# A change to a kernel

A Trainium2 kernel in Tile. Each change is traced through the code before it is run; then its result is given, and at the end why.

## The inputs

From the reference program:

~~~python
D_MODEL = 1024
BATCH = 1
SEQ = 512
DEPTH = 1
SB_HEADS = 8
SB_HEAD_DIM = 64
SB_WIDTH = SB_HEADS * SB_HEAD_DIM
Q_BLOCK = 128
RW_HEADS = 8
RW_HEAD_DIM = 64
RW_WIDTH = RW_HEADS * RW_HEAD_DIM
DECAY_LORA = 64
ICLR_LORA = 64
GATE_LORA = 128
GN_EPS = 64e-5
D_FF = 4 * D_MODEL
PLE_DIM = 256
NORM_EPS = 1e-6
SB_COLS = 3 * SB_WIDTH
RW_COLS = 3 * RW_WIDTH + DECAY_LORA + ICLR_LORA + GATE_LORA
GATE_COLS = 2 * D_MODEL
IN_COLS = SB_COLS + RW_COLS + GATE_COLS
kernel_name = "hybrid_stickbreak_rwkv7_gated_block"
_drawn_inputs = setup_inputs
def setup_inputs(seed: int = 0) -> dict:
    key = jax.random.key(seed)
    ks = jax.random.split(key, 26)
    nrm = lambda k, shape, fan_in: jax.random.normal(k, shape, jnp.float32) * (fan_in ** -0.5)
    gain = lambda k, shape: 1.0 + 0.02 * jax.random.normal(k, shape, jnp.float32)
    L = DEPTH
    return {
        "x": jax.random.normal(ks[0], (BATCH, SEQ, D_MODEL), jnp.float32),
        "p": jax.random.normal(ks[1], (DEPTH, BATCH, SEQ, PLE_DIM), jnp.float32),
        "attn_norm_g": gain(ks[2], (L, D_MODEL)),
        "w_in": nrm(ks[3], (L, D_MODEL, IN_COLS), D_MODEL),
        "shift_mu": jax.random.uniform(ks[4], (L, RW_COLS), jnp.float32, 0.0, 1.0),
        "decay_w0": jax.random.uniform(ks[5], (L, RW_WIDTH), jnp.float32, -3.0, 1.0),
        "decay_w2": 0.5 * nrm(ks[6], (L, DECAY_LORA, RW_WIDTH), DECAY_LORA),
        "iclr_a0": 0.1 * jax.random.normal(ks[7], (L, RW_WIDTH), jnp.float32),
        "iclr_a2": 0.5 * nrm(ks[8], (L, ICLR_LORA, RW_WIDTH), ICLR_LORA),
        "gate_g2": nrm(ks[9], (L, GATE_LORA, RW_WIDTH), GATE_LORA),
        "k_k": 0.85 + 0.02 * jax.random.normal(ks[10], (L, RW_WIDTH), jnp.float32),
        "k_a": gain(ks[11], (L, RW_WIDTH)),
        "r_k": 0.1 * jax.random.normal(ks[12], (L, RW_HEADS, RW_HEAD_DIM), jnp.float32),
        "ln_x_w": gain(ks[13], (L, RW_WIDTH)),
        "ln_x_b": 0.01 * jax.random.normal(ks[14], (L, RW_WIDTH), jnp.float32),
        "w_up_sb": nrm(ks[15], (L, SB_WIDTH, D_MODEL), SB_WIDTH),
        "w_up_rw": nrm(ks[16], (L, RW_WIDTH, D_MODEL), RW_WIDTH),
        "w_out": nrm(ks[17], (L, D_MODEL, D_MODEL), D_MODEL),
        "mlp_norm_g": gain(ks[18], (L, D_MODEL)),
        "w_ff1": nrm(ks[19], (L, D_MODEL, D_FF), D_MODEL),
        "w_ff2": nrm(ks[20], (L, D_FF, D_MODEL), D_FF),
        "ple_norm_g": gain(ks[21], (L, D_MODEL)),
        "w_ple_gate": nrm(ks[22], (L, D_MODEL, D_MODEL), D_MODEL),
        "w_ple_proj": nrm(ks[23], (L, PLE_DIM, D_MODEL), PLE_DIM),
        "final_norm_g": gain(ks[24], (D_MODEL,)),
    }
def setup_inputs(seed=0):
    import zlib
    import numpy as np
    out = dict(_drawn_inputs(seed))
    spreads = {}
    factors = {'attn_norm_g': 4.111,
     'decay_w2': 4.08,
     'iclr_a0': 4.384,
     'k_k': 200.0,
     'k_a': 8.0,
     'ln_x_w': 200.0,
     'ln_x_b': 200.0,
     'mlp_norm_g': 23.814,
     'ple_norm_g': 200.0,
     'final_norm_g': 23.02,
     'p': 16.207,
     'w_ple_gate': 34.358,
     'w_ple_proj': 16.116}
    for name, (base, spread) in spreads.items():
        noise = np.random.default_rng([zlib.crc32(name.encode()), seed]).standard_normal(out[name].shape)
        drawn = base * np.exp(spread * noise) if base else spread * noise
        out[name] = __import__('jax').numpy.asarray(drawn.astype(out[name].dtype))
    for name, factor in factors.items():
        out[name] = (out[name] * factor).astype(out[name].dtype)
    return out
~~~

## The kernel

This version passes the check below. Parts that the changes do not touch are left out, as marked.

~~~python
from contextlib import ExitStack, nullcontext
from itertools import cycle, islice
import numpy as np
import concourse.bass as bass
import concourse.tile as tile
from concourse import mybir
from concourse._compat import with_exitstack
F32 = mybir.dt.float32
F32R = mybir.dt.float32r
BF16 = mybir.dt.bfloat16
AF = mybir.ActivationFunctionType
ALU = mybir.AluOpType
PSUM = bass.MemoryType.PSUM
DRAM = bass.MemoryType.DRAM
P = 128
T = 512
D = 1024
KT = D // P
HP = 4
C = 64
NC = T // C
CP = NC // 2
# ... lines 23 to 27 left out
for _name, _w in (("attn_g", 8), ("mlp_g", 8), ("ple_g", 8), ("final_g", 8), ("mu", 14), ("w0", 4), ("a0", 4),
# ... lines 29 to 32 left out
U_PLE, U_QKV, U_RW, U_GSB, U_GRW, U_UPSB, U_UPRW, U_OUT, U_FF1, U_FF2, U_GATE = range(11)
UNITS = {U_PLE: 2, U_QKV: 12, U_RW: 14, U_GSB: 8, U_GRW: 8, U_UPSB: 4, U_UPRW: 4, U_OUT: 8, U_FF1: 32, U_FF2: 32, U_GATE: 8}
UBASE = {}
_n = 0
for _u, _w in UNITS.items():
    UBASE[_u] = _n
# ... lines 39 to 41 left out
def make_consts():
# ... lines 43 to 47 left out
    parts[K_ONE] = np.full((P, P), 1.0 / D)
# ... lines 49 to 58 left out
    parts[K_CAUS] = np.where(i[:, None] >= i[None, :], -1e30, 0.0)
    off, n = {}, 0
    for k in sorted(parts):
        off[k] = n
        n += parts[k].shape[1]
    return np.ascontiguousarray(np.concatenate([parts[k] for k in sorted(parts)], 1).astype(np.float32)), off
CONSTS, COFF = make_consts()
NCONST = COFF[K_BO]
PADX = 504
PAD = 180
@with_exitstack
def tile_block(ctx: ExitStack, tc: tile.TileContext, xT, xt, pT, wts, lora, cols_d, gfin_d, consts_d, out, dbg=None):
    nc = tc.nc
    act, dve, pool, pe, sync = nc.scalar, nc.vector, nc.gpsimd, nc.tensor, nc.sync
    HALVES = (slice(0, 64), slice(64, 128))
    def r32(ap):
        return ap.bitcast(F32)
# ... lines 76 to 82 stand in the diff
    cst = const.tile([P, NCONST], F32, name="cst")
    cols = const.tile([P, NCOLS], F32, name="cols")
    bones = const.tile([P, P], F32R, name="bones")
    omm = const.tile([P, 14], F32, name="omm")
    const.tile([P, PAD], F32, name="pad")
    lora_w = const.tile([P, 1024], F32, name="lora_w")
    w2a2, g2 = lora_w[:, 0:512], lora_w[:, 512:1024]
    def cc(k, w):
        return cst[:, COFF[k]:COFF[k] + w]
    ident, onesd = cc(K_ID, P), cc(K_ONE, P)
    def col(name, i):
        return cols[:, COLS[name] + i:COLS[name] + i + 1]
    LNEXP = "natural_log_exp_and_others"
    act.preload_act_table_set(LNEXP)
    seq = []
    for hp in range(HP):
        seq += [(U_QKV, hp), (U_QKV, 4 + hp), (U_QKV, 8 + hp)]
    seq += [(U_RW, 12), (U_RW, 13)]
    def mixes(hp):
        return [(U_RW, 4 + hp), (U_RW, hp), (U_RW, 8 + hp)]
    FILL = [mixes(1) + [(U_GSB, 0), (U_GSB, 1)], mixes(2) + [(U_GSB, 2), (U_GSB, 3)], mixes(3) + [(U_GSB, 4), (U_GSB, 5)],
            [(U_GSB, 6), (U_GSB, 7)] + [(U_GRW, m) for m in range(4)],
# ... lines 105 to 116 stand in the diff
    AHEAD = 3
    homes = {}
    sources = {}
    def unit(i):
        return wts[UBASE[seq[i][0]] + seq[i][1]]
    def load_to(n):
# ... lines 123 to 129 stand in the diff
        while state["i"] < min(n, len(seq)):
# ... lines 131 to 137 stand in the diff
                hi = wpool.tile([P, 1024], F32R, name="w_hi")
                lo = wpool.tile([P, 1024], F32R, name="w_lo")
            act.copy(out=hi, in_=raw)
            dve.tensor_tensor(out=lo, in0=raw, in1=r32(hi), op=ALU.subtract)
            ready.setdefault(seq[i], []).append((hi, lo))
    def weights(*u):
        assert seq[state["used"]] == u, (seq[state["used"]], u)
        state["used"] += 1
        fetch_to(state["used"])
        state["due"] = 3
        return ready[u].pop(0)
    def mm3(ps, w, base, rhs, k, first, last, t=slice(0, T)):
        hi, lo = w
        xh, xl = rhs
        wh, wl = hi[:, base + k * P:base + (k + 1) * P], lo[:, base + k * P:base + (k + 1) * P]
        pe.matmul(ps, wh, xh[:, k, t], start=first, stop=False)
        pe.matmul(ps, wh, xl[:, k, t], start=False, stop=False)
        pe.matmul(ps, wl, xh[:, k, t], start=False, stop=last)
        step()
    def step():
        state["due"] -= 1
        if state["due"] == 0:
            fetch_to(state["used"] + AHEAD - 1, 1)
    def rows3(ps, w, rhs, tt, k, first, last, cs=slice(0, 512)):
        xh, xl = (r[:, :, tt * P:(tt + 1) * P] for r in rhs)
        for j in range(2):
            wh, wl = (p_.rearrange("p (j f) -> p j f", j=2)[:, j, cs] for p_ in w)
            pe.matmul(ps, xh[:, k + j], wh, start=first and j == 0, stop=False, skip_group_check=True)
            pe.matmul(ps, xh[:, k + j], wl, start=False, stop=False, skip_group_check=True)
            pe.matmul(ps, xl[:, k + j], wh, start=False, stop=last and j == 1, skip_group_check=True)
            step()
    def product(ps, w, rhs, nk=KT, base=0, t=slice(0, T)):
        for k in range(nk):
            mm3(ps, w, base, rhs, k, k == 0, k == nk - 1, t)
    def product_steps(ps, w, rhs):
        for k in range(KT):
            mm3(ps, w, 0, rhs, k, k == 0, k == KT - 1)
            yield
    def split(hi, lo, src):
        act.copy(out=hi, in_=src)
        dve.tensor_tensor(out=lo, in0=src, in1=r32(hi), op=ALU.subtract)
    def sum_squares(pool_, src, k, ssum):
# ... lines 180 to 182 left out
        sq = pool_.tile([P, T], F32, name="sq", bufs=2)[:, 0:src.shape[-1]]
        act.activation(out=sq, in_=src, func=AF.Square)
        if k == 1:
            dve.scalar_tensor_tensor(out=ssum, in0=sq, scalar=NORM_EPS * D / P, in1=ssum, op0=ALU.add, op1=ALU.add)
        else:
            dve.tensor_tensor(out=ssum, in0=ssum, in1=sq, op=ALU.add)
    def root(r, n, v):
        vi, ri = v.bitcast(mybir.dt.int32), r.bitcast(mybir.dt.int32)
        dve.tensor_scalar(out=ri, in0=vi, scalar1=1, scalar2=None, op0=ALU.logical_shift_right)
        dve.tensor_scalar(out=ri, in0=ri, scalar1=-1.0, scalar2=float(0x5f3759df), op0=ALU.mult, op1=ALU.add)
        for _ in range(3):
            dve.tensor_tensor(out=n, in0=r, in1=r, op=ALU.mult)
            dve.scalar_tensor_tensor(out=n, in0=n, scalar=-0.5, in1=v, op0=ALU.mult, op1=ALU.mult)
            dve.scalar_tensor_tensor(out=r, in0=n, scalar=1.5, in1=r, op0=ALU.add, op1=ALU.mult)
    def rsqrt(r, nt, src):
# ... lines 198 to 201 left out
        dve.scalar_tensor_tensor(out=r, in0=nt, scalar=1.5, in1=r, op0=ALU.add, op1=ALU.mult)
        return square
    def rstd_of(pool_, ps, ssum, r=None):
        n = ssum.shape[-1]
        pe.matmul(ps, onesd, ssum, start=True, stop=True)
        if r is None:
            r = pool_.tile([P, T], F32, name="rstd", bufs=2)[:, 0:n]
        nt = pool_.tile([P, T], F32, name="nt", bufs=1)[:, 0:n]
        state["square"] = rsqrt(r, nt, ps)
# ... lines 211 to 215 left out
    pa = sP.enter_context(tc.tile_pool(name="pa", bufs=1))
    psm = ctx.enter_context(tc.tile_pool(name="psm", bufs=2, space=PSUM))
    with ExitStack() as sA:
        h_hi = pa.tile([P, KT, T], F32R, name="h_hi")
        h_lo = pa.tile([P, KT, T], F32R, name="h_lo")
        h = (h_hi, h_lo)
        rs = pa.tile([P, T], F32, name="rs")
        def drive(*parts):
            parts = [list(p_) for p_ in parts]
            todo = [[n, g_, 0] for n, g_ in parts if n]
            while todo:
                t = min(todo, key=lambda x: (x[2] + 0.5) / x[0])
                t[2] += 1
                if next(t[1], "end") == "end":
                    todo.remove(t)
        t12 = pa.tile([P, T], F32, name="t12")
        t13 = pa.tile([P, T], F32, name="t13")
        def mixed(i, dst):
            w = weights(U_RW, i)
            ps = psm.tile([P, T], F32, name="ps_m")
            yield from product_steps(ps, w, h)
            u = pa.tile([P, T], F32, name="u", tag="gg", bufs=2)
            dve.tensor_tensor(out=u, in0=ps, in1=rs, op=ALU.mult)
            act.activation(out=dst, in_=u, func=AF.Copy, scale=omm[:, i:i + 1])
            dve.scalar_tensor_tensor(out=dst[:, 1:T], in0=u[:, 0:T - 1], scalar=col("mu", i),
                                     in1=dst[:, 1:T], op0=ALU.mult, op1=ALU.add)
        mix = {}
        def mixed_unit(i):
            mix[i] = pa.tile([P, T], F32, name="mix", bufs=4)
# ... lines 245 to 250 left out
        with ExitStack() as s1:
            p1 = s1.enter_context(tc.tile_pool(name="p1", bufs=2))
# ... lines 253 to 255 left out
            ZB = [0, 512, 1024, 896]
# ... lines 257 to 261 left out
            for _ in range(12):
# ... lines 263 to 265 left out
            raws = [wpool.tile([P, 1024], F32, name="w_raw", bufs=2) for _ in range(2)]
            first_w = [[wpool.tile([P, 1024], F32R, name=n) for n in ("w_hi", "w_lo")] for _ in range(2)]
            xs_in = {}
            def first_weights(i, part):
                cs = slice(part * 512, part * 512 + 512)
                sync.dma_start(out=raws[i][:, cs], in_=unit(i)[:, cs])
                split(first_w[i][0][:, cs], first_w[i][1][:, cs], raws[i][:, cs])
            def first_x(k):
# ... lines 274 to 277 left out
                dve.scalar_tensor_tensor(out=h_lo[:, k, :], in0=xs_in[k][1], scalar=col("attn_g", k), in1=r32(h_hi[:, k, :]),
                                         op0=ALU.mult, op1=ALU.subtract)
# ... lines 280 to 286 left out
            for k in range(4, KT):
                first_x(k)
            loaded.extend(raws)
            state["i"] = 2
            for i in range(2):
                ready[seq[i]] = [tuple(first_w[i])]
            fetch_to(3)
            for k in range(KT):
                sum_squares(p1, xs_in[k][1], k, ssum)
            sync.dma_start(out=cst, in_=consts_d[:, 0:NCONST])
            first = p1.tile([P, 4 * P], F32, name="first", tag="sums", bufs=1)
            sync.dma_start(out=first, in_=consts_d[:, NCONST:NCONST + 4 * P])
            tri, neg = (p1.tile([P, P], F32R, name=n, bufs=1) for n in ("tri", "neg"))
            ident_b, caus_b = (p1.tile([P, P], BF16, name=n, bufs=1) for n in ("ident_b", "caus_b"))
            def c1(k):
                return first[:, COFF[k] - NCONST:COFF[k] - NCONST + P]
# ... lines 303 to 307 left out
            def projected(hp, i, ps):
                if i == 0:
# ... lines 310 to 313 left out
                    for hh, (sl, ot) in enumerate((HALVES, HALVES[::-1])):
                        act.copy(out=qq[hh][sl], in_=t[sl])
                        pool.tensor_copy(out=qq[hh][ot], in_=t[sl])
                        dve.tensor_tensor(out=ql[hh][sl], in0=t[sl], in1=r32(qq[hh][sl]), op=ALU.subtract)
                    heads[hp] = [qq, ql]
                elif i == 1:
                    t = p1.tile([P, T], F32, name="kT", tag="qkv", bufs=3)
                    dve.tensor_tensor(out=t, in0=ps, in1=rs, op=ALU.mult)
                    kk = [p1.tile([P, T], F32R, name=f"kk{hh}") for hh in range(2)]
                    for hh, (sl, ot) in enumerate((HALVES, HALVES[::-1])):
                        act.copy(out=kk[hh][sl], in_=t[sl])
                        dve.tensor_tensor(out=kk[hh][ot], in0=t[sl], in1=r32(kk[hh][sl]), op=ALU.subtract)
                    heads[hp].append(kk)
# ... lines 327 to 330 left out
            def token_major(hp, t):
                ps = psm.tile([P, T], F32, name="ps_m")
# ... lines 333 to 335 left out
                ps4 = ps.rearrange("p (j h d) -> p j h d", j=4, h=2)
                act.copy(out=vv[:, :, :, 0, :], in_=ps4)
                dve.tensor_tensor(out=vv[:, :, :, 1, :], in0=ps4, in1=r32(vv[:, :, :, 0, :]), op=ALU.subtract)
                heads[hp] += [vv, p1.tile([P, T], F32, name="oo", bufs=1)]
            def projections(hp, which=range(3)):
                for i in which:
                    w = weights(U_QKV, i * 4 + hp)
                    ps = psm.tile([P, T], F32, name="ps_m") if (hp, i) > (1, 0) else ps_z()
# ... lines 344 to 346 left out
            def z(zt, j, lo=0, n=None):
                b = 0 if j == 0 else (2 if j == 2 else 1)
                s = ZB[j] - BANKS[b][0] + lo
                n = ZN[j] - lo if n is None else n
                return zt[b][:, s:s + n]
            def scores(hp, hh, got):
                qq, ql, kk = heads[hp][:3]
# ... lines 354 to 358 left out
                for b, js in BLOCKS:
                    zt[b] = ps_z()
                    for j in js:
                        s = slice(j * P, (j + 1) * P)
                        pe.matmul(z(zt, j), kk[hh][:, s], qq[hh][:, j * P:T], start=j < 3, stop=False, skip_group_check=True)
                        pe.matmul(z(zt, j), kk[hh][:, s], ql[hh][:, j * P:T], start=False, stop=False, skip_group_check=True)
# ... lines 365 to 370 left out
                    dve.scalar_tensor_tensor(out=e, in0=zt[b][:, :n], scalar=0.0, in1=e, op0=ALU.max, op1=ALU.add)
                    split(sph[:, s:s + n], spl[:, s:s + n], e)
                    if b == 1:
                        sums = p1.tile([P, 512], F32, name="sums", bufs=1)
                        hi, lo = (p1.tile([P, 640], F32R, name=name) for name in ("sums_hi", "sums_lo"))
                        for to, i in ((0, 2), (256, 1)):
                            for part, d in ((sph, hi), (spl, lo)):
                                pool.tensor_copy(out=d[:, to:to + P], in_=part[:, ZB[i]:ZB[i] + P])
                        dve.tensor_tensor(out=sums[:, 0:P], in0=sp[:, ZB[2] + P:ZB[2] + 2 * P], in1=sp[:, ZB[3]:ZB[3] + P], op=ALU.add)
                        split(hi[:, P:2 * P], lo[:, P:2 * P], sums[:, 0:P])
                        for c, other in ((0, sp[:, ZB[2]:ZB[2] + P]), (P, sums[:, 0:P])):
                            dve.tensor_tensor(out=sums[:, 256 + c:384 + c], in0=sp[:, ZB[1] + P + c:ZB[1] + 2 * P + c], in1=other, op=ALU.add)
                        pool.tensor_copy(out=hi[:, 384:640], in_=sums[:, 256:512])
                        pool.tensor_tensor(out=lo[:, 384:640], in0=sums[:, 256:512], in1=r32(hi[:, 384:640]), op=ALU.subtract)
                        got["later"] = hi, lo
                    yield
            def attend(hp, hh, got):
# ... lines 388 to 393 left out
                def output(js):
                    for j in js:
                        for part in (wh, wl):
                            pe.matmul(ps_o[:, j * P:T], vv[:, j, hh, :, :].rearrange("p a d -> p (a d)"),
                                      part[:, ZB[j]:ZB[j] + ZN[j]], start=j == 2 and part is wh, stop=j == 0 and part is wl,
                                      skip_group_check=True)
                before = ()
                for b, js in BLOCKS:
                    s, n = BANKS[b]
                    for part in (sph, spl):
                        pe.matmul(zt[b][:, :n], tri, part[:, s:s + n], start=False, stop=False, skip_group_check=True)
                    j = js[0]
                    for part, later in zip((sph, spl), got["later"]):
                        after = (later[:, 256:640], later[:, 0:256], part[:, ZB[3]:ZB[3] + P])[j]
# ... lines 408 to 413 left out
                    before = js
# ... lines 415 to 423 left out
            pss = [psm.tile([P, T], F32, name="ps_m") for _ in range(2)]
# ... lines 425 to 443 left out
            def early():
                for hp in range(1, HP):
                    yield from projections(hp)
                yield from early_mixes()
# ... lines 448 to 467 left out
        with ExitStack() as s2:
            p2 = s2.enter_context(tc.tile_pool(name="p2", bufs=1))
# ... lines 470 to 473 left out
            with tc.issue_after(state["exp"].ins):
                load = act.preload_act_table_set("sigmoid_and_others")
# ... lines 476 to 486 left out
            NBIG, NMID = 9, 3
# ... lines 488 to 525 left out
            def fill(u, i):
# ... lines 527 to 530 left out
                if u == U_UPSB:
# ... lines 532 to 539 left out
                    for m in range(2):
                        ga = tmp()
# ... lines 542 to 551 left out
                ps = psm.tile([P, T], F32, name="ps_m")
# ... lines 553 to 561 left out
            def prepare(hp, got):
# ... lines 563 to 567 left out
                with tc.issue_after(state["load"].ins):
# ... lines 569 to 572 left out
                with tc.issue_after(state["load"].ins):
# ... lines 574 to 582 left out
                state["norm"] = rsqrt(rr, sq, rn)
# ... lines 584 to 602 left out
                dve.scalar_tensor_tensor(out=ke, in0=ke, scalar=1.0, in1=k_, op0=ALU.add, op1=ALU.mult)
# ... lines 604 to 637 left out
                for g in range(2):
                    yield
                    pss = [ps_gen() for _ in range(2)]
                    for c in range(4):
                        cp, q = g * 2 + c // 2, c % 2
                        for hh, sl in enumerate(HALVES):
                            pe.matmul(pss[hh][:, c * P:(c + 1) * P], BK[sl, 2 * cp + 1 - q, :, :].rearrange("p s t -> p (s t)"),
                                      Q[sl, cp, 1 + 2 * q:3 + 2 * q, :], start=True, stop=True)
                    for hh in range(2):
                        ps4 = pss[hh].rearrange("p (cp s t) -> p cp s t", cp=2, s=4)
                        pk = slice(hh * 4 + 2 * g, hh * 4 + 2 * g + 2)
                        dve.tensor_tensor(out=LM[:, pk], in0=ps4[:, :, 1:3, :],
                                          in1=strict.rearrange("p (o u t) -> p o u t", o=1, u=1).broadcast_to([P, 2, 2, C]),
                                          op=ALU.mult)
                        dve.tensor_tensor(out=DE[:, hh, g * 4:g * 4 + 4, :].rearrange("p (cp q) t -> p cp q t", q=2),
                                          in0=ps4[:, :, 0::3, :],
# ... lines 654 to 673 left out
                for r, rows in enumerate(QUADS):
# ... lines 675 to 677 left out
                dve.tensor_reduce(out=L8, in_=own8.rearrange("p k (b i) -> p k i b", b=4), axis=mybir.AxisListType.X, op=ALU.add)
# ... lines 679 to 686 left out
                for r, rows in enumerate(QUADS):
                    dve.transpose(out=N[rows], in_=LM[rows, :, r // 2, r % 2 * 32:r % 2 * 32 + 32])
                dve.tensor_tensor(out=N, in0=N, in1=o8.broadcast_to([P, 8, 32]), op=ALU.mult)
                for i in range(7):
# ... lines 691 to 693 left out
                    dve.tensor_tensor(out=Xt[:, :, i + 1:8], in0=Xt[:, :, i + 1:8], in1=t, op=ALU.add)
# ... lines 695 to 697 left out
                for r, rows in enumerate(QUADS):
# ... lines 699 to 708 left out
                dve.tensor_tensor(out=X, in0=ps[:, :, 0], in1=X, op=ALU.add)
                yield
                ps = times(slice(0, 1))
                dve.tensor_tensor(out=X, in0=ps[:, :, 0], in1=X, op=ALU.add)
# ... lines 713 to 732 left out
                for cp in range(CP):
                    for hh in range(2):
                        j = cp * 2 + hh
                        for q, (own, oth) in enumerate((HALVES, HALVES[::-1])):
# ... lines 737 to 741 left out
                W = p2.tile([P, CP, 2, C], F32, name="W", tag="mid", bufs=NMID)
                for g in range(2):
# ... lines 744 to 748 left out
                    ps4 = ps.rearrange("p (c h x) -> p c h x", c=2, h=2)
                    act.copy(out=W[:, g * 2:g * 2 + 2], in_=ps4[:, :, :, C:P])
                    act.copy(out=UV0[:, g * 2:g * 2 + 2], in_=ps4[:, :, :, 0:C])
                yield
                ps = ps_gen()
                for cp in range(CP):
                    pe.transpose(out=ps[:, cp * P:(cp + 1) * P], in_=W[:, cp].rearrange("p h x -> p (h x)"), identity=ident)
                act.copy(out=Q[:, :, 0::5, :], in_=ct(ps))
                got.update(Q=Q, DE=DE, UV=UV, UV0=UV0, BKt=BKt, gc_=gc_, bon=bon)
            def scan(hp, got):
# ... lines 759 to 761 left out
                S = None
                for c in range(NC):
                    yield
                    cp, q = c // 2, 1 - c % 2
                    half, oth = HALVES[q], HALVES[1 - q]
                    psu = ps_chain()
                    if S is None:
                        pool.tensor_copy(out=UV[half, cp, q, :], in_=UV0[half, cp, :, :].rearrange("p h x -> p (h x)"))
                    else:
                        pe.matmul(psu[:, 0:P], Q[:, cp, 4 * q:4 * q + 2, :].rearrange("p s t -> p (s t)"), S, start=True, stop=True)
                        dve.tensor_tensor(out=UV[half, cp, q, :], in0=psu[half, 0:P],
                                          in1=UV0[half, cp, :, :].rearrange("p h x -> p (h x)"), op=ALU.add)
                    if c < NC - 1:
# ... lines 775 to 780 left out
                        if S is None:
                            for sl in HALVES:
                                dve.tensor_scalar(out=Sn[sl, sl], in0=ps[sl, 0:C], scalar1=gc[sl], scalar2=None, op0=ALU.mult)
                        else:
                            Sg = p2.tile([P, C], F32, name="Sg", bufs=4)
                            for sl in HALVES:
                                pool.tensor_scalar(out=Sg[sl], in0=S[sl, sl], scalar1=gc[sl], scalar2=None, op0=ALU.mult)
                                dve.scalar_tensor_tensor(out=Sn[sl, sl], in0=ps[sl, 0:C], scalar=gc[sl], in1=Sg[sl],
                                                         op0=ALU.mult, op1=ALU.add)
                    for hh in range(2):
                        sl = HALVES[hh]
                        pe.matmul(psu[oth, sl], DE[:, hh, 2 * cp + q, :], UV[:, cp, q, sl], start=S is None, stop=True, skip_group_check=True)
                    act.copy(out=y[oth, cp, :], in_=psu[oth, 0:P])
                    if c < NC - 1:
                        S = Sn
# ... lines 796 to 800 left out
                dve.tensor_reduce(out=st[:, 0, :], in_=y3, axis=mybir.AxisListType.X, op=ALU.add)
                dve.scalar_tensor_tensor(out=y3, in0=each(0), scalar=-1.0 / C, in1=y3, op0=ALU.mult, op1=ALU.add)
                sq = p2.tile([P, CP, P], F32, name="sq2", tag="gn", bufs=2)
                act.activation(out=sq, in_=y, func=AF.Square)
                dve.tensor_reduce(out=st[:, 1, :], in_=sq.rearrange("p c (h x) -> p (c h) x", h=2), axis=mybir.AxisListType.X, op=ALU.add)
                dve.tensor_scalar(out=st[:, 1, :], in0=st[:, 1, :], scalar1=1.0 / C, scalar2=GN_EPS, op0=ALU.mult, op1=ALU.add)
# ... lines 807 to 814 left out
                dve.tensor_tensor(out=yf, in0=yf, in1=bon, op=ALU.add)
                ps = ps_chain()
                pe.matmul(ps, g2[:, csl], t13, start=True, stop=True)
                dve.tensor_tensor(out=o_rw[:, hp, :], in0=yf, in1=ps, op=ALU.mult)
                if orw:
                    split(orw[0][:, hp, :], orw[1][:, hp, :], o_rw[:, hp, :])
            def filling(units):
                for u in units:
                    yield from fill(*u)
            got = [{} for _ in range(HP)]
            for st in range(HP + 1):
                parts = [(len(FILL[st]) * KT, filling(FILL[st]))]
                if st < HP:
                    parts.append((28, prepare(st, got[st])))
                if st > 0:
                    parts.append((11, scan(st - 1, got[st - 1])))
                drive(*parts)
# ... lines 832 to 851 stand in the diff
        for kp in range(KT // 2):
            ps = ps_main().rearrange("p (j t) -> p j t", j=2)
            for j in range(2):
                for t in range(2):
                    k = kp * 2 + j
                    pe.transpose(out=ps[:, j, t * P:(t + 1) * P], in_=xs[:, half * 2 + t, k * P:(k + 1) * P], identity=ident)
            for j in range(2):
                k = kp * 2 + j
                t2 = slice(half * 256, half * 256 + 256)
                act.activation(out=hx[0][:, k, t2], in_=ps[:, j], func=AF.Copy, scale=col(gname, k))
                dve.scalar_tensor_tensor(out=hx[1][:, k, t2], in0=ps[:, j], scalar=col(gname, k), in1=r32(hx[0][:, k, t2]),
                                         op0=ALU.mult, op1=ALU.subtract)
    def embeddings(tts, w, dst):
        for tt in tts:
            ps = ps_main()
            rows3(ps, w, pin, tt, 0, True, True)
            act.copy(out=dst(tt), in_=ps)
    def norm_of(pool_, name):
        st = pool_.tile([P, 3, TT], F32, name=name)
        sq = pool_.tile([P, D], F32, name="sqj", tag="T2a")
        for tt in range(TT):
            act.activation(out=sq, in_=xs[:, tt, :], func=AF.Square, accum_out=st[:, 0, tt:tt + 1])
# ... lines 874 to 890 stand in the diff
                act.activation(out=gb, in_=gb, func=AF.Sigmoid)
            if m % 2 == 0:
                w = weights(U_UPRW, m // 2)
            ps = ps_main()
# ... lines 895 to 927 stand in the diff
        for tt in range(TT):
            dg = p4.tile([P, P], F32, name="dg", bufs=2)
# ... lines 930 to 939 stand in the diff
            r = lower[m] = p4.tile([P, T], F32, name="rk", bufs=4)
        else:
            r = p4.tile([P, T], F32, name="r")
        dve.scalar_tensor_tensor(out=r, in0=ps, scalar=0.0, in1=rs2, op0=ALU.max, op1=ALU.mult)
        act.activation(out=r, in_=r, func=AF.Square)
        sums = const.tile([P, 4, HT], F32, name="sums", tag="lora_w")
        lo_, hi_ = r[:, 0:HT], r[:, HT:T]
        if m < 4:
            split(fA11[0][:, m], fA11[1][:, m], lo_)
# ... lines 949 to 1002 stand in the diff
            if qd == 0 and m < 2:
                continue
            if qd == 0 and m == 2:
                spread()
# ... lines 1007 to 1039 stand in the diff
    r4 = p4.tile([P, 3, TT], F32, name="r4")
    def gated(ps, tt, cs, i):
        n = ps.shape[-1]
        t = p4.tile([P, T], F32, name="t4", bufs=3)[:, 0:n]
        s_ = act.activation(out=t, in_=ps, func=AF.Sigmoid, scale=r3[:, tt:tt + 1])
        dve.tensor_tensor(out=t, in0=t, in1=ple[:, tt, cs], op=ALU.mult)
        dve.tensor_tensor(out=xs[:, tt, cs], in0=xs[:, tt, cs], in1=t, op=ALU.add)
        sq = p4.tile([P, T], F32, name="sq4", bufs=2)[:, 0:n]
        if i == 2:
            with tc.issue_after(s_.ins):
                act.preload_act_table_set(LNEXP)
            return s_, dve.scalar_tensor_tensor(out=sq, in0=xs[:, tt, cs], scalar=1.0, in1=xs[:, tt, cs], op0=ALU.mult, op1=ALU.mult,
                                                accum_out=s4[:, tt, i:i + 1])
        else:
            act.activation(out=sq, in_=xs[:, tt, cs], func=AF.Square, accum_out=s4[:, tt, i:i + 1])
    def finished(tt, after=None):
        v, r, n = (r4[:, i, tt:tt + 1] for i in range(3))
        dve.tensor_reduce(out=v, in_=s4[:, tt, :], axis=mybir.AxisListType.X, op=ALU.add)
        dve.tensor_scalar(out=v, in0=v, scalar1=1.0 / D, scalar2=NORM_EPS, op0=ALU.mult, op1=ALU.add)
        (root if tt < TT - 1 else rsqrt)(r, n, v)
        with tc.issue_after(after[0].ins) if after else nullcontext():
            act.activation(out=xg[tt], in_=xg[tt], func=AF.Copy, scale=r)
        sync.dma_start(out=out[:, tt, COLHALF[0]], in_=xg[tt])
        o = p4.tile([P, T], F32, name="o", bufs=3)
        with tc.issue_after(after[1].ins) if after else nullcontext():
# ... lines 1065 to 1071 stand in the diff
        dve.tensor_tensor(out=xg[tt], in0=xs[:, tt, COLHALF[0]], in1=gfin[:, COLHALF[0]], op=ALU.mult)
    ws = [weights(U_GATE, 4 + kk) for kk in range(4)]
    for tt in range(TT):
        parts = (slice(0, 512),) if tt < TT - 1 else (slice(0, 256), slice(256, 512))
        for i, cs in enumerate(parts):
            ps = ps_main()
            for kk in range(4):
                rows3(ps[:, cs], ws[kk], hx, tt, kk * 2, kk == 0, kk == 3, cs)
            last = gated(ps[:, cs], tt, slice(512 + cs.start, 512 + cs.stop), 1 + i)
        if tt > 0:
            finished(tt - 1, last)
    finished(TT - 1)
def layout(i):
    a = {k: np.asarray(v) for k, v in i.items()}
    def feat(x):
        return np.ascontiguousarray(x.T.reshape(-1, P, T).transpose(1, 0, 2))
    def units(w):
        k, m = w.shape
# ... lines 1090 to 1099 left out
    parts = {
        U_PLE: rows(a["w_ple_proj"][0]),
# ... lines 1102 to 1107 left out
        U_OUT: rows(a["w_out"][0]),
        U_FF1: units(a["w_ff1"][0]),
        U_FF2: np.concatenate([rows(ff2[q * 1024:(q + 1) * 1024]) for q in range(4)], 0),
        U_GATE: rows(a["w_ple_gate"][0]),
    }
    wts = np.ascontiguousarray(np.concatenate([parts[u] for u in UNITS], 0))
    lora = np.ascontiguousarray(np.concatenate(
        [np.concatenate([a["decay_w2"][0], a["iclr_a2"][0]], 0), a["gate_g2"][0]], 1))
    vecs = {"attn_g": a["attn_norm_g"], "mlp_g": a["mlp_norm_g"], "ple_g": a["ple_norm_g"], "final_g": a["final_norm_g"],
# ... lines 1117 to 1119 left out
    return {"in_xT_dram": feat(a["x"][0]), "in_xt_dram": np.ascontiguousarray(a["x"][0].reshape(-1, P, D).transpose(1, 0, 2)),
            "in_pT_dram": feat(a["p"][0, 0]), "in_wts_dram": wts, "in_lora_dram": lora,
            "in_cols_dram": cols, "in_gfin_dram": np.ascontiguousarray(np.broadcast_to(a["final_norm_g"], (P, D))),
            "in_consts_dram": CONSTS}
def kernel(**inputs):
# ... lines 1125 to 1129 left out
    args.append(nc.dram_tensor("out_0_dram", (P, T // P, D), F32, kind="ExternalOutput").ap())
# ... lines 1131 to 1134 left out
    return np.ascontiguousarray(got.transpose(1, 0, 2)).reshape(1, T, D)
~~~

## The check

Each version is built for the chip and then run in the instruction-level simulator with its race detector on. The run must end, and the outputs must be finite and agree with the reference within bounds. A version can fail by a data race, a semaphore race, a deadlock, NaN or inf, wrong values, a read of memory that it has not written, or a refusal by the build. The simulator fills memory that was never written with NaN and refuses most reads of bytes that still belong to an earlier tile. Tile gives a tile its slot at its first write; tiles of one tag take their slots in the order in which the code first writes them, while other ready work may be reordered; a deadlock over slots is found when the kernel is built.

## Change 1, to the kernel above

~~~diff
--- before.py
+++ after.py
@@ -76,7 +76,7 @@
     const = ctx.enter_context(tc.tile_pool(name="const", bufs=1))
     wpool = ctx.enter_context(tc.tile_pool(name="wpool", bufs=3))
     dpool = ctx.enter_context(tc.tile_pool(name="dpool", bufs=1, space=DRAM))
-    ple_d = dpool.tile([P, T // P, 512], F32, name="ple_d")
+    ple_d = dpool.tile([P, T // P, D], F32, name="ple_d")
     o_sb = dpool.tile([P, HP, T], F32, name="o_sb")
     gates = dpool.tile([P, 2 * KT, T], F32, name="gates")
     upsb = dpool.tile([P, KT, T], F32, name="upsb")
@@ -105,12 +105,13 @@
             [(U_GRW, m) for m in range(4, 8)] + [(U_UPSB, m) for m in range(4)]]
     seq += mixes(0) + sum(FILL, [])
     seq += [(U_UPRW, m) for m in range(4)]
-    seq += [(U_OUT, m) for m in range(8)]
-    seq += [(U_PLE, 0)]
+    def sevenths(u, qd, which=range(7)):
+        return [(u, qd, i, p_) for i in which for p_ in range(2)]
+    seq += sevenths(U_OUT, 0, (0, 1)) + [(U_PLE, 0)] + sevenths(U_OUT, 0, range(2, 7))
+    seq += [(U_PLE, 1)]
     for qd in range(4):
         seq += [(U_FF1, qd * 8 + m) for m in range(8)]
-        seq += [(U_FF2, qd, i, p_) for i in range(7) for p_ in range(2)]
-    seq += [(U_PLE, 1)]
+        seq += sevenths(U_FF2, qd)
     seq += [(U_GATE, m) for m in range(8)]
     ready, loaded = {}, []
     state = {"i": 0, "used": 0, "due": 0}
@@ -123,7 +124,7 @@
         while len(loaded) < min(n, len(seq)):
             i = len(loaded)
             loaded.append(None)
-            if seq[i][0] != U_FF2:
+            if seq[i] not in sources:
                 loaded[i] = wpool.tile([P, 1024], F32, name="w_raw", bufs=2)
                 sync.dma_start(out=loaded[i], in_=unit(i))
     def fetch_to(n, ahead=0):
@@ -131,7 +132,7 @@
             i = state["i"]
             state["i"] += 1
             load_to(i + 1 + ahead)
-            raw = loaded[i] if seq[i][0] != U_FF2 else sources[seq[i]]()
+            raw = sources[seq[i]]() if seq[i] in sources else loaded[i]
             if seq[i] in homes:
                 hi, lo = homes[seq[i]]()
             else:
@@ -832,20 +833,24 @@
     px = ctx.enter_context(tc.tile_pool(name="px", bufs=1, side="right"))
     TT = T // P
     xs = px.tile([P, TT, D], F32, name="xs")
-    hx = [px.tile([P, KT, T], F32R, name=f"hx{i}") for i in range(2)]
+    outS = [px.tile([P, 4, 4, T // 2], F32R, name=f"outS{i}", tag=f"hx{i}") for i in range(2)]
     px.tile([P, PADX], F32, name="padx")
     pins = pr.tile([P, 2, 2, T], F32R, name="pins", tag="o_rw")
     pin = [pins[:, i] for i in range(2)]
     COLHALF = (slice(0, 512), slice(512, D))
     ps4 = ctx.enter_context(tc.tile_pool(name="ps4", bufs=6, space=PSUM))
-    banks = cycle((psm, psm) + (ps4,) * 6)
+    banks = cycle((psm, psm, ps4, ps4))
     def ps_main():
-        return next(banks).tile([P, T], F32, name="ps_m")
-    def by_token(u, i, rhs, half):
-        pss = [ps_main() for _ in range(TT)]
+        return next(banks).tile([P, T], F32, name="ps_m", bufs=2)
+    def ps_kept():
+        return ps4.tile([P, T], F32, name="ps_k", bufs=4)
+    def by_token(u, rhs, between):
+        pss = [ps_kept() for _ in range(TT)]
         for kk in range(4):
-            w = weights(u, i + half * 4 + kk)
+            w = weights(u, kk)
             for tt in range(TT):
+                if (kk, tt) == (0, 2):
+                    between()
                 rows3(pss[tt], w, rhs, tt, kk * 2, kk == 0, kk == 3)
         return pss
     def gained(gname, half):
@@ -874,17 +879,95 @@
         dve.tensor_scalar(out=st[:, 0, :], in0=st[:, 0, :], scalar1=1.0 / D, scalar2=NORM_EPS, op0=ALU.mult, op1=ALU.add)
         root(st[:, 1, :], st[:, 2, :], st[:, 0, :])
         return st[:, 1, :]
+    HT = T // 2
+    def minus(out, a, b):
+        dve.tensor_tensor(out=out, in0=a, in1=b, op=ALU.subtract)
+    def plus(out, a, b):
+        dve.tensor_tensor(out=out, in0=a, in1=b, op=ALU.add)
+    def part(two, j):
+        return [t[:, :, j] for t in two]
+    def by_halves(r, sums, low, A2, S, k):
+        lo_, hi_ = r[:, 0:HT], r[:, HT:T]
+        split(A2[0][:, k], A2[1][:, k], r.rearrange("p (j t) -> p j t", j=2))
+        plus(sums[:, 1], low[:, HT:T], hi_)
+        minus(sums[:, 2], sums[:, 1], low[:, 0:HT])
+        minus(sums[:, 3], lo_, sums[:, 2])
+        split(S[0][:, k], S[1][:, k], sums[:, 1:4])
+    class Seven:
+        RIGHT = ("B11", "B21", "T2", "B11", "B12", "B22", "B21")
+        BLOCK = {"B11": 0, "B21": 2, "B12": 4, "B22": 6}
+        def __init__(self, u, qd, home, left, early):
+            self.at, self.home, self.left, self.blocks = (u, qd), home, left, {}
+            before = {4: (self.T1, 0), 5: (self.T1, 1), 7: (self.T4, 0), 8: (self.T4, 1)}
+            if not early:
+                before = {4: (self.early, 0), 5: (self.early, 1), 6: (self.T1, 0), 7: (self.T1, 1), 8: (self.T4, 0), 9: (self.T4, 1)}
+            def source(i, p_):
+                f, a = before.get(2 * i + p_, (lambda a: None, 0))
+                f(a)
+                return self.blocks[self.RIGHT[i], p_]
+            for i in range(7):
+                for p_ in range(2):
+                    sources[(u, qd, i, p_)] = lambda i=i, p_=p_: source(i, p_)
+        def load(self, n, p_):
+            t = self.blocks[n, p_] = self.home(n, p_)
+            u, qd = self.at
+            sync.dma_start(out=t, in_=wts[UBASE[u] + qd * 8 + self.BLOCK[n] + p_])
+        def early(self, p_):
+            b = self.blocks
+            minus(b["B12", p_], b["B22", p_], b["B12", p_])
+            b["T2", p_] = self.home("T2", p_)
+            plus(b["T2", p_], b["B12", p_], b["B11", p_])
+        def T1(self, p_):
+            b = self.blocks
+            minus(b["B11", p_], b["B22", p_], b["T2", p_])
+        def T4(self, p_):
+            b = self.blocks
+            minus(b["B21", p_], b["B21", p_], b["T2", p_])
+        def product(self, i, pss, between=None):
+            op = self.left[i]
+            first = pss is None
+            pss = pss or [(ps_main if i == 1 else ps_kept)() for _ in range(2)]
+            for p_ in range(2):
+                w = weights(*self.at, i, p_)
+                for t2 in range(2):
+                    rows3(pss[t2], w, op, t2, p_ * 2, first and p_ == 0, p_ == 1)
+                if p_ == 0 and between:
+                    between()
+            return pss
+        def to_x(self, pss, th, half):
+            for t2 in range(2):
+                xb = xs[:, th * 2 + t2, COLHALF[half]]
+                dve.tensor_tensor(out=xb, in0=pss[t2], in1=xb, op=ALU.add)
+        def run(self, after=None, between=None):
+            V = self.product(0, None)
+            self.to_x(V, 0, 0)
+            self.to_x(self.product(1, None), 0, 0)
+            if after:
+                after()
+            V = self.product(2, V)
+            self.to_x(V, 0, 1)
+            W = self.product(3, None)
+            self.to_x(W, 1, 1)
+            V = self.product(4, V)
+            self.to_x(V, 1, 1)
+            W = self.product(5, W)
+            self.to_x(W, 0, 1)
+            V = self.product(6, V, between)
+            self.to_x(V, 1, 0)
     with ExitStack() as s3:
         p3 = s3.enter_context(tc.tile_pool(name="p3", bufs=1))
-        mg = [pa.tile([P, KT, T], F32R, name="mg0", tag="h_lo"), p3.tile([P, KT, T], F32R, name="mg1")]
-        for tt in range(TT):
-            sync.dma_start(out=xs[:, tt, :], in_=xt[:, tt, :])
-        praw = p3.tile([P, 2, T], F32, name="praw")
-        sync.dma_start(out=praw, in_=pT)
+        mA2_ = pa.tile([P, 2, 4, 2, HT], F32R, name="mA2", tag="h_lo")
+        mA2 = [mA2_[:, i] for i in range(2)]
+        mS3 = [p3.tile([P, 4, HT], F32R, name=f"mS3{i}") for i in range(2)]
+        mA11, mS1, mS2, mS4 = (part(outS, j) for j in range(4))
+        wout = Seven(U_OUT, 0, lambda n, p_: (wpool.tile([P, 1024], F32, name="w_raw", bufs=2) if n == "T2" else
+                                              p3.tile([P, 1024], F32, name=f"{n}{'ab'[p_]}")),
+                     (mA11, part(mA2, 0), mS2, mS1, mS3, mS4, part(mA2, 1)), False)
+        low = {}
         for m in range(8):
             early = {0: ("mix", "mix"), 1: ("mix", "mix"), 2: ("gg", "gg")}.get(m)
             ga, gb = (pa.tile([P, T], F32, name=n, tag=early[j], bufs=4 if early[j] == "mix" else 2) if early else
-                      p3.tile([P, T], F32, name=n, bufs=3) for j, n in enumerate(("ga", "gb")))
+                      p3.tile([P, T], F32, name=n, bufs=(5, 3)[j]) for j, n in enumerate(("ga", "gb")))
             sync.dma_start(out=ga, in_=upsb[:, m, :])
             sync.dma_start(out=gb, in_=gates[:, KT + m, :])
             with tc.issue_after(state["norm"].ins):
@@ -895,33 +978,47 @@
             product(ps, w, orw, nk=4, base=m % 2 * 512)
             dve.tensor_tensor(out=gb, in0=ps, in1=gb, op=ALU.mult)
             dve.tensor_tensor(out=ga, in0=ga, in1=gb, op=ALU.add)
-            split(mg[0][:, m, :], mg[1][:, m, :], ga)
-        split(pin[0], pin[1], praw)
-        for half in range(2):
-            pss = by_token(U_OUT, 0, mg, half)
+            if m < 4:
+                low[m] = ga
+                split(mA11[0][:, m], mA11[1][:, m], ga[:, 0:HT])
+                for n, p_ in ((("B11", 0), ("B11", 1)), (("B21", 0), ("B21", 1)), (("B12", 0), ("B22", 0)), (("B12", 1), ("B22", 1)))[m]:
+                    wout.load(n, p_)
+            else:
+                by_halves(ga, const.tile([P, 4, HT], F32, name="sums", tag="lora_w"), low[m - 4], mA2, outS_ := [t[:, :, 1:4] for t in outS], m - 4)
+                sync.dma_start(out=xs[:, m - 4, :], in_=xt[:, m - 4, :])
+        for k in range(2):
+            praw = p3.tile([P, T], F32, name="gb", bufs=3)
+            sync.dma_start(out=praw, in_=pT[:, k, :])
+            split(pin[0][:, k, :], pin[1][:, k, :], praw)
+        def kept(tt, half, pool_, tag, n):
+            t = pool_.tile([P, 512], F32, name="pl", tag=tag, bufs=n)
+            embeddings((tt,), state["ple"], lambda tt: t)
+            sync.dma_start(out=ple_d[:, tt, COLHALF[half]], in_=t)
+        def after():
+            sums = const.tile([P, 4, HT], F32, name="sums", tag="lora_w")
+            for k in range(4):
+                minus(sums[:, k], low[k][:, 0:HT], low[k][:, HT:T])
+            split(mS3[0], mS3[1], sums)
+            state["ple"] = weights(U_PLE, 0)
             for tt in range(TT):
-                dve.tensor_tensor(out=xs[:, tt, COLHALF[half]], in0=pss[tt], in1=xs[:, tt, COLHALF[half]], op=ALU.add)
+                kept(tt, 0, p3, "gb", 3)
+        def turn():
+            hx.extend(px.tile([P, KT, T], F32R, name=f"hx{i}") for i in range(2))
+            gained("mlp_g", 0)
+        hx = []
+        wout.run(after, turn)
     sP.close()
     sM = ctx.enter_context(ExitStack())
     p4 = sM.enter_context(tc.tile_pool(name="p4", bufs=1))
-    HT = T // 2
     fA11, fS3 = ([p4.tile([P, 4, HT], F32R, name=f"{n}{i}") for i in range(2)] for n in ("fA11", "fS3"))
     fA2 = [p4.tile([P, 4, 2, HT], F32R, name=f"fA2{i}") for i in range(2)]
     fS = [p4.tile([P, 4, 3, HT], F32R, name=f"fS{i}") for i in range(2)]
-    def part(two, j):
-        return [t[:, :, j] for t in two]
     LEFT = (fA11, part(fA2, 0), part(fS, 1), part(fS, 0), fS3, part(fS, 2), part(fA2, 1))
     rs2 = p4.tile([P, T], F32, name="rs2")
-    w = weights(U_PLE, 0)
-    def kept(tt):
-        t = p4.tile([P, 512], F32, name="pl", tag="rk", bufs=4)
-        return t
-    for half in range(2):
-        for tt in (half * 2, half * 2 + 1):
-            t = kept(tt)
-            embeddings((tt,), w, lambda tt: t)
-            sync.dma_start(out=ple_d[:, tt, :], in_=t)
-        gained("mlp_g", half)
+    state["ple"] = weights(U_PLE, 1)
+    for tt in range(TT):
+        kept(tt, 1, p4, "rk", 4)
+    gained("mlp_g", 1)
     r2 = norm_of(p4, "st2")
     def spread():
         ps = ps_main()
@@ -930,10 +1027,6 @@
             dve.tensor_scalar(out=dg, in0=ident, scalar1=r2[:, tt:tt + 1], scalar2=float(D), op0=ALU.mult, op1=ALU.mult)
             pe.matmul(ps[:, tt * P:(tt + 1) * P], onesd, dg, start=True, stop=True)
         act.copy(out=rs2, in_=ps)
-    def minus(out, a, b):
-        dve.tensor_tensor(out=out, in0=a, in1=b, op=ALU.subtract)
-    def plus(out, a, b):
-        dve.tensor_tensor(out=out, in0=a, in1=b, op=ALU.add)
     lower = {}
     def squared(ps, m):
         if m < 4:
@@ -949,54 +1042,15 @@
             minus(sums[:, 0], lo_, hi_)
             split(fS3[0][:, m], fS3[1][:, m], sums[:, 0])
         else:
-            k, low = m - 4, lower[m - 4]
-            split(fA2[0][:, k], fA2[1][:, k], r.rearrange("p (j t) -> p j t", j=2))
-            plus(sums[:, 1], low[:, HT:T], hi_)
-            minus(sums[:, 2], sums[:, 1], low[:, 0:HT])
-            minus(sums[:, 3], lo_, sums[:, 2])
-            split(fS[0][:, k], fS[1][:, k], sums[:, 1:4])
-    blocks = {}
-    def load_block(qd, n, p_):
-        i = {"B11": 0, "B21": 2, "B12": 4, "B22": 6}[n] + p_
-        t = blocks[n, p_] = p4.tile([P, 1024], F32, name=f"{n}{'ab'[p_]}")
-        sync.dma_start(out=t, in_=wts[UBASE[U_FF2] + qd * 8 + i])
-    def sums_early(p_):
-        minus(blocks["B12", p_], blocks["B22", p_], blocks["B12", p_])
-        blocks["T2", p_] = p4.tile([P, 1024], F32, name=f"T2{'ab'[p_]}")
-        plus(blocks["T2", p_], blocks["B12", p_], blocks["B11", p_])
-    def T1(p_):
-        minus(blocks["B11", p_], blocks["B22", p_], blocks["T2", p_])
-    def T4(p_):
-        minus(blocks["B21", p_], blocks["B21", p_], blocks["T2", p_])
-    RIGHT = ("B11", "B21", "T2", "B11", "B12", "B22", "B21")
-    BEFORE = {4: lambda: T1(0), 5: lambda: T1(1), 7: lambda: T4(0), 8: lambda: T4(1)}
-    for qd in range(4):
-        for i in range(7):
-            for p_ in range(2):
-                def source(i=i, p_=p_):
-                    BEFORE.get(2 * i + p_, lambda: None)()
-                    return blocks[RIGHT[i], p_]
-                sources[U_FF2, qd, i, p_] = source
+            by_halves(r, sums, lower[m - 4], fA2, fS, m - 4)
+    quarters = [Seven(U_FF2, qd, lambda n, p_: p4.tile([P, 1024], F32, name=f"{n}{'ab'[p_]}"), LEFT, True) for qd in range(4)]
     LOADS = [[("B12", 0), ("B22", 0)], [("B11", 0), ("B12", 1)], [("B22", 1), ("B11", 1)], [("B21", 0), ("B21", 1)]]
-    def seventh(qd, i, pss):
-        op = LEFT[i]
-        first, last = pss is None, True
-        pss = pss or [ps_main() for _ in range(2)]
-        for p_ in range(2):
-            w = weights(U_FF2, qd, i, p_)
-            for t2 in range(2):
-                rows3(pss[t2], w, op, t2, p_ * 2, first and p_ == 0, p_ == 1)
-        return pss
-    def to_x(pss, th, half):
-        for t2 in range(2):
-            xb = xs[:, th * 2 + t2, COLHALF[half]]
-            dve.tensor_tensor(out=xb, in0=pss[t2], in1=xb, op=ALU.add)
     for qd in range(4):
         waiting = []
         for m in range(8):
             w = weights(U_FF1, qd * 8 + m)
             for l in LOADS[m] if m < 4 else ():
-                load_block(qd, l[0], l[1])
+                quarters[qd].load(*l)
             ps = ps_main()
             product(ps, w, hx)
             waiting.append((ps, m))
@@ -1007,33 +1061,17 @@
             while waiting:
                 squared(*waiting.pop(0))
             if m in (2, 4):
-                sums_early(m // 2 - 1)
-        V = seventh(qd, 0, None)
-        to_x(V, 0, 0)
-        to_x(seventh(qd, 1, None), 0, 0)
-        V = seventh(qd, 2, V)
-        to_x(V, 0, 1)
-        W = seventh(qd, 3, None)
-        to_x(W, 1, 1)
-        V = seventh(qd, 4, V)
-        to_x(V, 1, 1)
-        W = seventh(qd, 5, W)
-        to_x(W, 0, 1)
-        V = seventh(qd, 6, V)
-        to_x(V, 1, 0)
+                quarters[qd].early(m // 2 - 1)
+        quarters[qd].run(between=(lambda: gained("ple_g", 0)) if qd == 3 else None)
     sM.close()
     p4 = ctx.enter_context(tc.tile_pool(name="p5", bufs=1))
     wg = [p4.tile([P, 4, 1024], F32R, name=f"wg{i}") for i in range(2)]
     for kk in range(4):
         homes[(U_GATE, 4 + kk)] = lambda kk=kk: [t[:, kk, :] for t in wg]
     ple = p4.tile([P, TT, D], F32, name="ple")
-    sync.dma_start(out=ple[:, :, COLHALF[0]], in_=ple_d)
+    sync.dma_start(out=ple, in_=ple_d)
     gfin = p4.tile([P, D], F32, name="gfin")
     sync.dma_start(out=gfin, in_=gfin_d)
-    w = weights(U_PLE, 1)
-    for half in range(2):
-        gained("ple_g", half)
-        embeddings((half * 2, half * 2 + 1), w, lambda tt: ple[:, tt, COLHALF[1]])
     r3 = norm_of(p4, "st3")
     s4 = p4.tile([P, TT, 4], F32, name="s4")
     dve.memset(s4, 0.0)
@@ -1065,7 +1103,7 @@
             dve.scalar_tensor_tensor(out=o, in0=xs[:, tt, COLHALF[1]], scalar=r, in1=gfin[:, COLHALF[1]], op0=ALU.mult, op1=ALU.mult)
         sync.dma_start(out=out[:, tt, COLHALF[1]], in_=o)
     xg = []
-    pss = by_token(U_GATE, 0, hx, 0)
+    pss = by_token(U_GATE, hx, lambda: gained("ple_g", 1))
     for tt in range(TT):
         gated(pss[tt], tt, COLHALF[0], 0)
         xg.append(p4.tile([P, T], F32, name="xg", bufs=TT))
~~~

### Trace

1. Hunks in order.
- `ple_d` grows to `D` columns in DRAM.
- `seq`: U_OUT becomes 14 units of two-index form. PLE 0 sits after the first four and PLE 1 after the last.
- `load_to`/`fetch_to` test `sources` instead of `U_FF2`.
- `hx` becomes `outS` (tag `hx{i}`). PSUM splits into `ps_m` (2 in `psm`, 2 in `ps4`) and `ps_k` (4 in `ps4`). `by_token` gets a callback.
- New `by_halves` and class `Seven`. s3 is rewritten with `mA2_` (tag `h_lo`), `mS3`, eight B tiles, `ga` bufs 5, `low`, `after`, `turn`.
- The second PLE half moves before FF. FF uses `Seven`. `gained("ple_g", 0)` moves into the last quarter and `gained("ple_g", 1)` into `by_token`.

2. Does the use order match `seq`? Uses run: UPRW 0..3, `product(0)` and `product(1)` (4 units), `weights(U_PLE, 0)` in `after()`, products 2..6 (10 units), `weights(U_PLE, 1)`, then per quarter 8 FF1 and 14 FF2, then GATE 0..7. `seq` lists exactly that, so the assertion in `weights` holds.

3. Could a U_OUT unit be loaded before `sources` knows it? That would make a DMA of the wrong unit. Fetching runs to `used + 2` with one more load. The last fill unit is UPSB 3, after which UPRW 0 and 1 are fetched and UPRW 2 loaded. `wout = Seven(...)` is built before `weights(U_UPRW, 0)`. OUT(0,0) is first examined under UPRW 1 and fetched under UPRW 2, at m=4. Closed; FF2 units come far after `quarters`.

4. Are the blocks present at fetch? Loads: m=0 B11a,b; m=1 B21a,b; m=2 B12a,B22a; m=3 B12b,B22b. OUT(0,0) returns `blocks["B11", 0]` at m=4. Unit 4 calls `early(0)`: B12 becomes B22-B12, and T2 is B12+B11. Unit 6 calls T1(0): B11 becomes B22-T2. Units 8 and 9 run T4: B21 becomes B21-T2. The raw B11 is split at units 0 and 1 and the raw B21 at 2 and 3, all earlier. Unit 8 returns B12 (T3), 10 B22, 12 B21. Every read has a writer.

5. Slots of `w_raw` (2): first writes run UPRW 3, PLE 0, T2a, T2b, PLE 1, FF1 0. T2a is last read by T4(0) at unit 8, T2b by T4(1) at unit 9. PLE 1's DMA is written in the code at unit 13's fetch. Each waiter needs only earlier work, so no cycle. `w_hi`/`w_lo` (3): during the four embeddings, PLE 0, OUT(2,0), OUT(2,1) are held. Three fit.

6. Is the algebra right? A11 is k below 4 with low tokens, A21 the same k with high tokens, A12 and A22 the upper k. `by_halves` gives sums 1: A21+A22 = S1; 2: S1-A11 = S2; 3: A12-S2 = S4. They go to `outS` planes 1, 2, 3, with A11 in plane 0. `mS3` is `low[k][:, 0:HT]` minus `low[k][:, HT:T]`, A11-A21. The left list A11, A12, S2, S1, S3, S4, A22 meets right list B11, B21, T2, T1, T3, B22, -T4. Then C11 = P1+P2; C12 = (P1+S2T2)+(S1T1+S4B22); C22 = U3+S1T1; C21 = U3-A22T4. `run` adds exactly those to (0,0), (0,1), (1,1), (1,0). BLOCK offsets 0, 2, 4, 6 match the old `half * 4 + kk` order. Values agree; the hi/lo three-pass products remain.

7. Lifetime of `low`: m=0,1 use the four `mix` slots, m=2 both `gg`, m=3..7 five `ga` slots with `bufs=(5, 3)[j]`. Nothing overwrites low[0..3] before `after()`. `gb` (3) cycles through m=3..7, two `praw`, four `pl`, each consumed by a split, an add or a DMA. `sums` on tag `lora_w` follows the `lora_w` reads; planes 1..3 are written before `sums[:, 1:4]` is read, and `after` writes all four.

8. `hx` over `outS`: 4·4·256 = 4096 elements equals 8·512. `turn` runs inside product 6 after p_=0, whose left operand is `part(mA2, 1)`. The last `outS` read (S4) was product 5. So the release precedes the first `hx` write. `gained("mlp_g", 0)` reads `xs` token tiles 0 and 1, and their final additions were (0,0) after product 1 and (0,1) after product 5. Product 6 touches only (1,0). Ordered and complete. `hx = []` is assigned before `wout.run`.

9. PSUM: 2+2+4 = 8 banks. V and W take two `ps_k` each; the next quarter's V reuses two of these four after their last `to_x`. In quarter 0, `waiting` holds m0, m1, m2, then `spread()` takes a fourth `ps_main`. The cycle psm, psm, ps4, ps4 gives exactly four distinct slots, so `rs2` gets made and m0 drains. Tight, but no cycle. `by_token` holds four `ps_k` while `gained` uses `ps_m`. A pending V sum is in its own bank, so a transpose clearing written bits in its bank cannot disturb it; the Trainium skill's PSUM page confines that clearing to the bank written.

10. `gained("ple_g", 0)` at qd=3 overwrites `hx` low tokens: the last FF1 read them earlier, and `xs` 0,1 are final by product 5. In `by_token`, the call at (0, 2) writes the high tokens before tt=2 reads them. `homes` for GATE 4 are set before by_token's kk=2 fetches it.

11. `ple_d`: half 0 written in `after`, half 1 after `weights(U_PLE, 1)`, whole read later as [P, 4, 1024]. Every column is written. `pin` is split before `after`.

12. SBUF: p3 is 8192 (`mS3`) + 32768 + 10240 + 6144 = 57344 bytes. Printed `pa` is 51200 bytes (`h_hi`, `h_lo` 32768; `rs`, `t12`, `t13` 6144; `gg` 4096; `mix` 8192). Sum 108544. The FF pool, which stands beside the same const, wpool, px and pins, holds 8192+8192+16384+24576+2048+32768+8192+1024+8192+2048+48 = 111664 and is unchanged in size. So the new stage needs 3120 bytes less than one that already fits. Unseen tiles of `pa` or of pools in `sP` could exceed this; where `orw` lives is left out.

13. Legality: `outS_ := [...]` as a positional argument parses. The new sums and differences are DVE operations in SBUF at partition 0 with matching shapes. `home`, `left` and `early` do not shadow methods, since `self.early` is distinct from the parameter.

14. Weighing: no fault found. The riskiest new access is the `hx` write over `outS` in `turn`, closed by product 6 using `part(mA2, 1)` after product 5 consumed the last plane. The residual risk is left-out space in `pa`, which would show as a build refusal. Forecast: it should pass.

Verdict before the run: it passes the check (chance of passing: 83 in 100).

### Result

The version passed the check.

## Why change 1 passed

A near version deadlocked:

~~~text
DeadlockException: Deadlock detected!
Tile ps_m_4734 (needed by I-4736, InstMatmult from kernel.py::166) is waiting for a slot of tag 'ps_m' (without tag= or offset=, a tile's tag is its name) of pool 'psm' (bufs=2); all of that tag's slots are held by ps_m_4567, ps_m_4568.
Tile hx0_4860 (needed by I-4867, InstActivation from kernel.py::864) is waiting for a slot of tag 'hx0' (without tag= or offset=, a tile's tag is its name) of pool 'px' (bufs=1); all of that tag's slots are held by outS0_4308.
[cut]
~~~

From that version to this one:

~~~diff
--- before.py
+++ after.py
@@ -840,9 +840,11 @@
     COLHALF = (slice(0, 512), slice(512, D))
     ps4 = ctx.enter_context(tc.tile_pool(name="ps4", bufs=6, space=PSUM))
-    banks = cycle((psm, psm) + (ps4,) * 6)
+    banks = cycle((psm, psm, ps4, ps4))
     def ps_main():
-        return next(banks).tile([P, T], F32, name="ps_m")
+        return next(banks).tile([P, T], F32, name="ps_m", bufs=2)
+    def ps_kept():
+        return ps4.tile([P, T], F32, name="ps_k", bufs=4)
     def by_token(u, rhs, between):
-        pss = [ps_main() for _ in range(TT)]
+        pss = [ps_kept() for _ in range(TT)]
         for kk in range(4):
             w = weights(u, kk)
@@ -925,5 +927,5 @@
             op = self.left[i]
             first = pss is None
-            pss = pss or [ps_main() for _ in range(2)]
+            pss = pss or [(ps_main if i == 1 else ps_kept)() for _ in range(2)]
             for p_ in range(2):
                 w = weights(*self.at, i, p_)
~~~

The weak place is PSUM slots while an accumulator stays open. In `run`, `V` from `product(0, None)` is held until product 2, and again until products 4 and 6. `W` from `product(3, None)` must start before product 6.

The passing version gives both to `ps_kept()`, whose tag `ps_k` has `bufs=4`: two for `V`, two for `W`. Short-lived tiles rotate through four separate `ps_m` slots, so neither group blocks the other.

The near version drew everything from `cycle((psm, psm) + (ps4,) * 6)`, eight slots long. The `m` loop takes eight tiles, so `V` takes the two `psm` slots. Product 1 takes two and `after()` four, so `W` comes round to the same two. The message fits: `ps_m_4734` waits in `psm` for `ps_m_4567` and `ps_m_4568`, by this count `W` and `V`.

`V` cannot be freed first. Product 6 must add to `V` after `to_x(V, 1, 1)`, which follows `to_x(W, 1, 1)` on the same `xs` block, and product 3 never runs. `hx0_4860` waits behind it, because later products still read `outS`.

In the earlier kernel only four tiles, counting `V`, separated the starts of `V` and `W`, so the same cycle gave them different slots. The deciding rule, slots per tag with waits found at build, comes from the code and the message.

On a chip. No chip run of this version is shown, and a pass in the simulator leaves that open.

The trace in hindsight. The forecast was right. Step 9 decided it: `V` and `W` take two `ps_k` each, four in all, beside four `ps_m`, and the `spread()` count of four `ps_main` recounts correctly. It counted slots but did not follow why `W` must start before `V` is freed, the chain through `xs` that a shared rotation turns into a deadlock. Step 12 rested partly on left-out lines: unseen tiles of `pa` and the home of `orw`; the pass settles that space doubt. Its sums, 57344, 51200, 108544 and 111664, recount. The pass also settles the `hx` over `outS` handover in step 8.

To carry over. When a change puts extra tiles between two accumulators drawn from one rotating set of PSUM slots, count the rotation to see whether the second lands on the first while it is still open. Then check whether the work that would free the first can run before the second, with the weight slots counted too.
